# A change to a kernel

A Trainium2 kernel in Tile for eight cores. Each change is traced through the code before it is run; then its result is given, and at the end why.

## The inputs

From the reference program:

~~~python
D_MODEL = 1024
BATCH = 1
SEQ = 256
DEPTH = 2
GRID_W = 64
NA_HEADS = 4
NA_HEAD_DIM = 64
NA_KH = 8
NA_KW = 16
NA_QB = 16
MLA_HEADS = 4
MLA_Q_LORA = 256
MLA_KV_LORA = 128
MLA_NOPE = 64
MLA_ROPE = 32
MLA_V = 64
GQA_HEADS = 8
GQA_KV_HEADS = 2
GQA_HEAD_DIM = 64
N_BRANCHES = 3
FFN_HIDDEN = -(-8 * D_MODEL // (3 * 256)) * 256
Q_BLOCK = 128
ROPE_THETA = 10000.0
AXIAL_THETA = 10000.0
NORM_EPS = 1e-6
N_MOD = 6
kernel_name = "hybrid_na_mla_gqa_encoder"
_drawn_inputs = setup_float32
def setup_float32(seed: int = 0) -> dict:
    key = jax.random.key(0)
    ks = jax.random.split(key, 24)
    f32 = jnp.float32
    def w(k, shape, fan_in):
        return jax.random.normal(k, shape, f32) * fan_in ** -0.5
    def gain(k, shape):
        return 1.0 + 0.02 * jax.random.normal(k, shape, f32)
    L, D = DEPTH, D_MODEL
    return {
        "x": jax.random.normal(ks[0], (BATCH, SEQ, D), f32),
        "c": jax.random.normal(ks[1], (BATCH, D), f32),
        "ada_w": w(ks[2], (L, D, N_MOD * D), D),
        "ada_b": 0.02 * jax.random.normal(ks[3], (L, N_MOD * D), f32),
        "norm_mix_g": gain(ks[4], (L, D)),
        "norm_ffn_g": gain(ks[5], (L, D)),
        "w_in": w(ks[6], (L, D, _in_cols()), D),
        "na_rpb": 0.1 * jax.random.normal(ks[7], (L, NA_HEADS, 2 * NA_KH - 1, 2 * NA_KW - 1), f32),
        "mla_q_norm_g": gain(ks[8], (L, MLA_Q_LORA)),
        "mla_kv_norm_g": gain(ks[9], (L, MLA_KV_LORA)),
        "mla_w_uq": w(ks[10], (L, MLA_Q_LORA, MLA_HEADS * (MLA_NOPE + MLA_ROPE)), MLA_Q_LORA),
        "mla_w_ukv": w(ks[11], (L, MLA_KV_LORA, MLA_HEADS * (MLA_NOPE + MLA_V)), MLA_KV_LORA),
        "gqa_q_norm_g": gain(ks[12], (L, GQA_HEAD_DIM)),
        "gqa_k_norm_g": gain(ks[13], (L, GQA_HEAD_DIM)),
        "w_br_na": w(ks[14], (L, NA_HEADS * NA_HEAD_DIM, D), NA_HEADS * NA_HEAD_DIM),
        "w_br_mla": w(ks[15], (L, MLA_HEADS * MLA_V, D), MLA_HEADS * MLA_V),
        "w_br_gqa": w(ks[16], (L, GQA_HEADS * GQA_HEAD_DIM, D), GQA_HEADS * GQA_HEAD_DIM),
        "w_out": w(ks[17], (L, D, D), D),
        "ffn_w_gate_up": w(ks[18], (L, D, 2 * FFN_HIDDEN), D),
        "ffn_w_down": w(ks[19], (L, FFN_HIDDEN, D), FFN_HIDDEN),
        "final_norm_g": gain(ks[20], (D,)),
    }
def setup_float32(seed=0):
    import zlib
    import numpy as np
    out = dict(_drawn_inputs(seed))
    spreads = {}
    factors = {'norm_mix_g': 6.47,
     'norm_ffn_g': 3.02,
     'na_rpb': 4.574,
     'mla_q_norm_g': 8.0,
     'mla_kv_norm_g': 8.0,
     'gqa_q_norm_g': 8.0,
     'gqa_k_norm_g': 8.0,
     'final_norm_g': 2.969}
    for name, (base, spread) in spreads.items():
        noise = np.random.default_rng([zlib.crc32(name.encode()), seed]).standard_normal(out[name].shape)
        drawn = base * np.exp(spread * noise) if base else spread * noise
        out[name] = __import__('jax').numpy.asarray(drawn.astype(out[name].dtype))
    for name, factor in factors.items():
        out[name] = (out[name] * factor).astype(out[name].dtype)
    return out
def setup_inputs():
    return {k: jnp.asarray(v).astype(jnp.bfloat16) for k, v in setup_float32(0).items()}
~~~

## The kernel

This version passes the check below. Parts that the changes do not touch are left out, as marked.

~~~python
import numpy as np
import ml_dtypes
from concourse import mybir
import concourse.bass as bass
BF = mybir.dt.bfloat16
F16 = mybir.dt.float16
F32 = mybir.dt.float32
ACT = mybir.ActivationFunctionType
ALU = mybir.AluOpType
AX = mybir.AxisListType
ALL8 = ("core_a", "core_b", "hbm")
L, S, D = 2, 256, 1024
FH = 352
EPS = 1e-6
C_QN, C_QG, C_CQ, C_CKV, C_KR, C_KG, C_KN, C_VG, C_VN = 0, 64, 192, 448, 576, 608, 672, 736, 800
WCOLS = 864
XS = 1.0 / 16
def input_shard_spec():
    return {
        "c": (None, ALL8),
        "ada_w": (None, ALL8, None),
        "w_br_na": (None, None, ALL8),
        "w_br_mla": (None, None, ALL8),
        "w_br_gqa": (None, None, ALL8),
        "w_out": (None, None, ALL8),
        "ffn_w_down": (None, None, ALL8),
    }
def _tables():
# ... lines 29 to 33 left out
    def group(pos):
        ang = (pos[:, None].astype(np.float32) * inv[None, :].astype(np.float32)).astype(np.float64)
        c, s = np.cos(ang), np.sin(ang)
        return np.concatenate([c, c], 1), np.concatenate([-s, s], 1)
    ct, st = group(pos_t)
# ... lines 39 to 42 left out
    for half in range(2):
        for tab, kr, gq in ((cos[0], ct, cg), (cos[1], st, sg)):
            for ch in range(2):
                tab[half, :, ch * 96:ch * 96 + 32] = kr[ch * 128:(ch + 1) * 128]
# ... lines 47 to 52 left out
    for half in range(2):
        tr[half, 0:32] = ct[half * 128:(half + 1) * 128].T
        tr[half, 32:64] = st[half * 128:(half + 1) * 128].T
    c = np.arange(64)
    ws = np.clip(c - 8, 0, 48)
    valid = (c[None, :] >= ws[:, None]) & (c[None, :] < ws[:, None] + 16)
    vflip = valid[::-1]
    m = np.tile(vflip, (2, 4)).astype(np.float32)
# ... lines 61 to 69 left out
def kernel(tc, ins, outs):
    nc = tc.nc
    ins = {k: v if isinstance(v, bass.AP) else v[:] for k, v in ins.items()}
    pe, dve, act, pool_e, sp = nc.tensor, nc.vector, nc.scalar, nc.gpsimd, nc.sync
    nat_np, tr_np, mask_np, ij_np = _tables()
# ... lines 75 to 79 left out
    with contextlib.ExitStack() as es:
        cp = es.enter_context(tc.sbuf_pool(name="cp", bufs=1))
        wk = es.enter_context(tc.sbuf_pool(name="wk", bufs=1))
        pp = es.enter_context(tc.psum_pool(name="pp", bufs=1))
        ET = mybir.EngineType
        es.enter_context(tc.manual_schedule(engines={ET.Activation, ET.PE, ET.DVE, ET.Pool, ET.SP}))
        def bank(i, shape, dt=F32, name="bk"):
            return pp.tile(shape, dt, name=name, tag=f"b{i}")
        def dma(out, in_, eng=None):
            in_ = in_ if isinstance(in_, bass.AP) else in_[:]
            (eng or sp).dma_start(out=out, in_=in_)
        def tables(name):
            act.preload_act_table_set(name)
        SILU, LNEXP = "silu_and_others", "natural_log_exp_and_others"
        xn = cp.tile([128, 2, D], BF, name="xn")
# ... lines 95 to 97 left out
        HC = (118, 117, 117)
# ... lines 99 to 103 left out
        ccol = cp.tile([128, 1], BF, name="ccol")
        dma(ccol[:], ins["c"].rearrange("o d -> d o"))
        ij = cp.tile([128, 2, 128], BF, name="ij")
        dma(ij[:], ij_d[:])
        adap = []
        def load_ada(l, q):
            adap.append(cp.tile([128, 2048], BF, name=f"ada{l}{q}", tag="adap", bufs=5))
            n = 1024 if l + q == 0 else 512
            for o in range(0, 2048, n):
                dma(adap[-1][:, o:o + n], ins["ada_w"][l][:, 2048 * q + o:2048 * q + o + n])
        load_ada(0, 0)
        vec = cp.tile([128, 2, 128], BF, name="vec")
# ... lines 116 to 132 left out
        gr = cp.tile([1, 2, L, 64], BF, name="gr")
# ... lines 134 to 137 left out
        ones = cp.tile([128, 512], BF, name="ones")
        dve.memset(ones[:], 1.0)
        ones32 = cp.tile([128, 128], F32, name="ones32")
        dve.memset(ones32[:], 1.0)
        epst = cp.tile([128, 2], F32, name="epst")
        dve.memset(epst[:, 0:1], EPS)
        dve.memset(epst[:, 1:2], EPS * XS * XS)
        def warm(n):
            ps = bank(7, [128, 512])
            for _ in range(n):
                pe.matmul(ps[:], lhsT=ones[:, 0:128], rhs=ones[:], start=True, stop=True)
        warm(9)
        ppid = pe.partition_id()
# ... lines 151 to 154 left out
        def load_attn(l, qs):
            W = ins["w_in"][l].rearrange("(k p) f -> p k f", p=128)
            if wq[l] is None:
                wq[l] = cp.tile([128, 8, WCOLS], BF, name=f"wq{l}")
# ... lines 159 to 171 left out
        def load_v(l):
            W = ins["w_in"][l].rearrange("(k p) f -> p k f", p=128)
            t2 = ins["w_in"][l][:, 1696:1952].rearrange("(k p) (t f) -> p k t f", p=128, t=2)
            w = wq[l]
            for q in range(1 + l):
                ks = slice(4 * q, 4 * q + 4) if l else slice(0, 8)
                dma(w[:, ks, C_VG:C_VG + 64], t2[:, ks, 1, bass.ds(hk * 64, 64)])
                dma(w[:, ks, C_VN:C_VN + 64], W[:, ks, bass.ds(h * 64 + 512, 64)])
        def load_small(l):
            wukv[l] = cp.tile([128, 128], BF, name=f"wukv{l}")
            dma(wukv[l][:], ins["mla_w_ukv"][l][:, bass.ds(h * 128, 128)])
            wuq[l] = cp.tile([128, 2, 96], BF, name=f"wuq{l}")
            dma(wuq[l][:], ins["mla_w_uq"][l].rearrange("(k p) f -> p k f", p=128)[:, :, bass.ds(h * 96, 96)])
            rb[l] = cp.tile([128, 4, 64], BF, name=f"rb{l}")
            rp = ins["na_rpb"]
            for i in range(2):
                src = bass.AP(rp.tensor, l * 1860 + (5 - i) * 31 - 48,
                              [[465, 4], [62, 2], [1, 64], [31, 4], [1, 64]])
                dma(rb[l][64 * i:64 * i + 64],
                    src[bass.ds(h, 1), bass.ds(hh, 1)].rearrange("a b p r c -> (a b p) r c"))
        def load_gate(l):
            wgt[l] = cp.tile([128, 8, 3, 128], BF, name=f"wgt{l}", tag="wgt")
            W = ins["w_in"][l].rearrange("(k p) f -> p k f", p=128)
            for b in range(3):
                for q in range(2):
                    ks = slice(4 * q, 4 * q + 4)
                    dma(wgt[l][:, ks, b], W[:, ks, bass.ds(spid * 128 + (1952 + 1024 * b), 128)])
        def load_out(l):
            wbn[l] = cp.tile([128, 4, 128], BF, name=f"wbn{l}")
            dma(wbn[l][0:64], ins["w_br_na"][l].rearrange("(h p) f -> p h f", p=64))
            dma(wbn[l][64:128], ins["w_br_mla"][l].rearrange("(h p) f -> p h f", p=64))
            wbg[l] = cp.tile([128, 4, 128], BF, name=f"wbg{l}")
            wg_ = ins["w_br_gqa"][l].rearrange("(h p) f -> p h f", p=128)
            for q in range(2):
                dma(wbg[l][:, 2 * q:2 * q + 2], wg_[:, 2 * q:2 * q + 2])
            wo[l] = cp.tile([128, 8, 128], BF, name=f"wo{l}")
            w_ = ins["w_out"][l].rearrange("(k p) f -> p k f", p=128)
            for q in range(4):
                dma(wo[l][:, 2 * q:2 * q + 2], w_[:, 2 * q:2 * q + 2])
        def load_gu(l, qs):
            if wgu[l] is None:
                wgu[l] = cp.tile([128, 8, 2, FH], BF, name=f"wgu{l}", tag="wgu")
            W = ins["ffn_w_gate_up"][l].rearrange("(k p) f -> p k f", p=128)
            for gq in qs:
                g, q = gq // 4, gq % 4
                ks = slice(2 * q, 2 * q + 2)
                dma(wgu[l][:, ks, g], W[:, ks, bass.ds(spid * FH + 2816 * g, FH)])
        def load_down(l):
            wdn[l] = cp.tile([128, 8, 3, 128], BF, name=f"wdn{l}", tag="big3")
            wd = ins["ffn_w_down"][l].rearrange("(r q) f -> r q f", r=8)
            for q in range(4):
                rs_ = slice(2 * q, 2 * q + 2)
                dma(wdn[l][0:117, rs_].rearrange("p r c f -> p r (c f)"),
                    wd[rs_, 0:351].rearrange("r (n c) f -> n r (c f)", c=3))
            dma(wdn[l][117:118, :, 0], wd[:, 351:352].rearrange("r n f -> n r f"))
        load_attn(0, range(2))
        nat = cp.tile([128, 2, 320], F32, name="nat")
        for q in range(2):
            dma(nat[:, q], nat_d[bass.ds(half, 1)].rearrange("o p t c -> (o p) t c")[:, q])
        xo = cp.tile([128, 2, 128], BF, name="xo")
        dma(xo[:], ins["x"][0].rearrange("(t p) d -> p t d", p=128)[:, :, bass.ds(spid * 128, 128)])
        load_small(0)
        trt = cp.tile([128, 128], F32, name="trt")
        dma(trt[64:128, :], tr_d[bass.ds(half, 1)].rearrange("o p c -> (o p) c"))
        mask = cp.tile([128, 2, 64], BF, name="mask")
# ... lines 237 to 241 left out
        def pair(nm, shape, dt=F16):
            return [cp.tile(shape, dt, name=f"{nm}{l}") for l in range(L)]
        XW = 264
        mod0a = cp.tile([128, 8, 16], F32, name="mod0a")
        mod0b = cp.tile([128, 8, 32], F32, name="mod0b")
        mod1a = cp.tile([128, 8, 16], F32, name="mod1a")
        mod1b = cp.tile([128, 8, 32], F32, name="mod1b")
        both = lambda nm, shape: [cp.tile(shape, F16, name=nm)] * L
# ... lines 250 to 253 left out
        h1 = [cp.tile([128, 8, (XW, 256)[u]], F16, name=f"h1{u}") for u in range(2)]
        sall = [cp.tile([8, 256], F32, name=f"sall{i}") for i in range(3)]
        stok = cp.tile([128, 8, 2], F32, name="stok")
        fin = cp.tile([128, 8, 2, 128], F16, name="fin")
        shared = [mod0a, mod0b, mod1a, mod1b, oall[0], mall[0], xall[0]] + [a[0] for a in aall] + h1 + sall + [stok, fin]
        NS = 23
# ... lines 260 to 262 left out
        def gather(dst, src, pat="R p f -> S p R f"):
            s = cc.sems[next(sem_i)]
            inc = cc.remote_dma_broadcast_einops(dst, src, remote_sem=s, repeat=pat)
            cc.wait_inc(s, inc, acquire=[dst])
        def bc(ap_, shape):
            return ap_.broadcast_to(shape)
        def stt(out, in0, scalar, in1, op0, op1, eng=None, **kw):
            (eng or dve).scalar_tensor_tensor(out, in0, scalar, in1, op0, op1, **kw)
        flat = lambda a: a.rearrange("p a b -> p (a b)")
        sc = cp.tile([128, 4], F32, name="sc")
        dve.tensor_scalar(sc[:, 0:1], ccol[:], -80.0, None, ALU.max)
        act.activation(sc[:, 1:2], sc[:, 0:1], ACT.Exp, scale=-1.0)
        dve.tensor_scalar(sc[:, 2:3], sc[:, 1:2], 1.0, None, ALU.add)
        dve.reciprocal(sc[:, 2:3], sc[:, 2:3])
        dve.tensor_tensor(sc[:, 3:4], sc[:, 2:3], ccol[:], ALU.mult)
        cs = cp.tile([128, 2], BF, name="cs")
# ... lines 279 to 281 left out
        id32 = cp.tile([128, 128], F32, name="id32")
        dve.tensor_copy(id32[:], ident)
        ssx = cp.tile([128, 2], F32, name="ssx")
        junk = [wk.tile([128, D], BF, name="junk", tag=("P", "PT")[t]) for t in range(2)]
        act.activation(junk[0][:], xn[:, 0], ACT.Square, accum_out=ssx[:, 0:1])
        act.activation(junk[1][:], xn[:, 1], ACT.Square, accum_out=ssx[:, 1:2])
        xT = [bank(i, [128, 4, 256], BF) for i in range(2)]
        for j in range(8):
            for t in range(2):
                pe.transpose(xT[j // 4][:, j % 4, 128 * t:128 * t + 128], xn[:, t, 128 * j:128 * j + 128], ident)
        def mod_mm(ws, b):
            n = 16 * len(ws)
            ps = bank(b, [128, n, 2])
            for j in range(n):
                pe.matmul(ps[:, j], lhsT=ws[j // 16][:, 128 * (j % 16):128 * (j % 16) + 128], rhs=cs[:],
                          start=True, stop=True)
            return ps
        def mod_send(ps, n, dst):
            m = wk.tile([128, n], F32, name=f"mp{n}")
            dve.tensor_reduce(out=m[:], in_=ps[:], axis=AX.X, op=ALU.add)
            gather(dst[:], m[:])
        mods = pair("mods", [128, 48], F32)
        def mod_sum(src, l, o, n):
            r_ = wk.tile([128, n], F32, name=f"mr{n}")
            dve.tensor_reduce(out=r_[:], in_=src[:].rearrange("p r f -> p f r"), axis=AX.X, op=ALU.add)
            b0 = rows["ada_b"] + 48 * l + o
            dve.tensor_tensor(mods[l][:, o:o + n], r_[:], vt[:, b0:b0 + n], ALU.add)
        ps_m = mod_mm(adap[0:1], 3)
        mod_send(ps_m, 16, mod0a)
        dg32 = cp.tile([128, 2, 128], F32, name="dg32")
        for t in range(2):
            dve.tensor_scalar(dg32[:, t], id32[:], ssx[:, t:t + 1], None, ALU.mult)
        ps_s = bank(4, [128, 256])
        pe.matmul(ps_s[:], lhsT=ones32[:], rhs=flat(dg32[:]), start=True, stop=True)
        lnx = wk.tile([128, 256], F32, name="lnr")
        act.activation(lnx[:], ps_s[:], ACT.Ln, bias=epst[:, 0:1], scale=1.0 / D)
        R0 = wk.tile([128, 256], F32, name="Rf", tag="Rf")
        act.activation(R0[:], lnx[:], ACT.Exp, scale=-0.5)
        vps = bank(2, [128, 2, 128], BF)
        for i in range(2):
            pe.transpose(vps[:, i], vec[:, i], ident)
        vt = cp.tile([128, 256], F32, name="vt")
        dve.tensor_copy(vt[:], flat(vps[:]))
        id16 = cp.tile([128, 128], F16, name="id16")
        dve.tensor_copy(id16[:], ident)
        warm(8)
        grow = [None] * L
        def prep_gain(l):
            grow[l] = cp.tile([1, 2, 320], BF, name=f"grow{l}")
            g_ = grow[l]
            pool_e.memset(g_[:], 1.0)
            for q in range(2):
                for (o, n, src) in ((32, 1, 1), (128, 1, 1), (192, 2, 0)):
                    for p_ in range(2 if q else 1):
                        i_ = gr[:, src, l]
                        o_ = g_[:, q, o:o + 64 * n].rearrange("o (n c) -> o n c", n=n)
# ... lines 338 to 344 left out
        A0 = cp.tile([128, 8], F32, name="A0")
        stt(A0[:], mods[0][:, 8:16], 1.0, vt[:, rows["mix"]:rows["mix"] + 8], ALU.add, ALU.mult)
        h0 = [cp.tile([128, 8, 256], F16, name=f"h0{u}") for u in range(2)]
        hf = cp.tile([128, 8, 256], F32, name="hf", tag="big3")
        for j in range(8):
            stt(hf[:, j], xT[j // 4][:, j % 4], A0[:, j:j + 1], R0[:], ALU.mult, ALU.mult)
            act.activation(h0[0][:, j], hf[:, j], ACT.Identity, bias=mods[0][:, j:j + 1])
        for j in range(8):
            if j != 6:
                stt(h0[1][:, j], hf[:, j], mods[0][:, j:j + 1], h0[0][:, j], ALU.add, ALU.subtract)
            else:
                pool_e.tensor_scalar(hf[:, j], hf[:, j], mods[0][:, j:j + 1], None, ALU.add)
                pool_e.tensor_tensor(h0[1][:, j], hf[:, j], h0[0][:, j], ALU.subtract)
        Aown, gown = [[None, None] for _ in range(L)], [[None, None] for _ in range(L)]
        def own_cols_a():
            Aown[1][0] = cp.tile([128, 1], F32, name="Aown10")
            g0 = rows["mix"] + 8
            t_ = wk.tile([128, 8], F32, name="aown")
            stt(t_[:], mods[1][:, 8:16], 1.0, vt[:, g0:g0 + 8], ALU.add, ALU.mult)
            dve.tensor_scalar(Aown[1][0][:], t_[:, bass.ds(dpid, 1)], XS, None, ALU.mult)
        def own_cols(l, i):
            b = 24 * i
            if i == 1:
                Aown[l][i] = cp.tile([128, 1], F32, name=f"Aown{l}{i}")
                g0 = rows[("mix", "ffn")[i]] + 8 * l
                t_ = wk.tile([128, 8], F32, name="aown")
                stt(t_[:], mods[l][:, b + 8:b + 16], 1.0, vt[:, g0:g0 + 8], ALU.add, ALU.mult)
                dve.tensor_scalar(Aown[l][i][:], t_[:, bass.ds(dpid, 1)], XS, None, ALU.mult)
            gown[l][i] = cp.tile([128, 1], F32, name=f"gown{l}{i}")
            dve.tensor_scalar(gown[l][i][:], mods[l][:, b + 16:b + 24][:, bass.ds(dpid, 1)],
                              0.5 if i == 0 else 1.0, None, ALU.mult)
        btok = cp.tile([128, WCOLS], F32, name="btok")
        bb = cp.tile([128, 8, 128], F16, name="bb")
        def attn_bias_rows():
            dve.tensor_copy(bb[:], bc(mods[1][:, 0:8].unsqueeze(2), [128, 8, 128]))
            dve.tensor_scalar(h1[0][:, :, 256:257], mods[1][:, 0:8].unsqueeze(2), 0.5, None, ALU.mult)
        def ffn_bias(l):
            dve.tensor_copy(xall[l][:, :, 256:257], mods[l][:, 24:32].unsqueeze(2))
        def attn_bias_tok(a, n, b):
            ps = bank(b, [128, n])
            def mm(ks):
                for k in ks:
                    pe.matmul(ps[:], lhsT=bb[:, k], rhs=wq[1][:, k, a:a + n], start=k == 0, stop=k == 7)
            return mm, lambda: dve.tensor_copy(btok[:, a:a + n], ps[:])
        cosg, sing, wuqg, wukvg, rbm = ([None] * L for _ in range(5))
        def prep_tab(l, b):
            tabs = []
            for q in range(2):
                ps = bank(b + q, [128, 320])
                pe.matmul(ps[:], lhsT=ones[0:1, 0:128], rhs=grow[l][:, q], start=True, stop=True)
                t_ = cp.tile([128, 320], F32, name=f"tab{l}{q}")
                dve.tensor_tensor(t_[:], ps[:], nat[:, q], ALU.mult)
                tabs.append(t_)
            cosg[l], sing[l] = tabs
        def prep_w(l):
            wukvg[l] = cp.tile([128, 128], F32, name=f"wukvg{l}")
            r = rows["mkv"] + l
            pool_e.tensor_scalar(wukvg[l][:], wukv[l][:], vt[:, r:r + 1], None, ALU.mult)
            wuqg[l] = cp.tile([128, 2, 128], F32, name=f"wuqg{l}")
            sc_ = 96.0 ** -0.5
            for k in range(2):
                g = vt[:, rows["mq"] + 2 * l + k:rows["mq"] + 2 * l + k + 1]
                pool_e.tensor_scalar(wuqg[l][:, k, 0:96], wuq[l][:, k], g, sc_, ALU.mult, ALU.mult)
                for p_ in range(2):
                    pool_e.tensor_copy(wuqg[l][:, k, 96 + 16 * p_:112 + 16 * p_],
                                       wuqg[l][:, k, 80 - 16 * p_:96 - 16 * p_])
        def prep_mask(l):
            rbm[l] = cp.tile([128, 256], BF, name=f"rbm{l}")
            t_ = wk.tile([128, 256], BF, name="rbt")
            mk = lambda i: bc(mask[:, i].unsqueeze(1), [128, 4, 64])
            t3 = t_[:].rearrange("p (r c) -> p r c", r=4)
            pool_e.tensor_tensor(t3, rb[l][:], mk(0), ALU.mult)
            pool_e.tensor_tensor(rbm[l][:].rearrange("p (r c) -> p r c", r=4), t3, mk(1), ALU.add)
        def rstd_tile(sa, b):
            ps = bank(b, [128, 256])
            pe.matmul(ps[:], lhsT=ones32[0:8, :], rhs=sa[:], start=True, stop=True)
            l_ = wk.tile([128, 256], F32, name="lnr")
            act.activation(l_[:], ps[:], ACT.Ln, bias=epst[:, 1:2], scale=XS * XS / D)
            r_ = wk.tile([128, 256], F32, name="Rf", tag="Rf")
            act.activation(r_[:], l_[:], ACT.Exp, scale=-0.5)
            return r_
        def rstd_tok(sa, own, b):
            ps = bank(b, [128, 2])
            for t in range(2):
                pe.matmul(ps[:, t:t + 1], lhsT=sa[:, 128 * t:128 * t + 128], rhs=ones32[0:8, 0:1], start=True, stop=True)
            l_ = wk.tile([128, 2], F32, name="lnt")
            act.activation(l_[:], ps[:, 0:2], ACT.Ln, bias=epst[:, 1:2], scale=XS * XS / D)
            r_ = wk.tile([128, 3], F32, name="rtok")
            act.activation(r_[:, 0:2], l_[:], ACT.Exp, scale=-0.5)
            if own:
                dve.tensor_copy(r_[:, 2:3], r_[:, bass.ds(dhalf, 1)])
            return r_
        xres = cp.tile([128, 256], F32, name="xres")
        def attention(l, H, sa):
            w = wq[l]
            own = bass.ds(phalf, 128)
            chunk = [slice(0, 128), slice(128, 256)]
            pc = [bank(2, [128, 288]), bank(3, [128, 288])]
            po = bank(5, [128, 448])
            lhs = lambda u, k, i: H[u][:, k, own] if i == 2 else H[u][:, k, chunk[i]]
            out = (pc[0], pc[1], po)
            cols = (slice(448, 736), slice(448, 736), slice(0, 448))
            lo = ((0, 224), (0, 224), (64, 448))
            order = [(k, i) for k in range(8) for i in range(3)] if l == 0 else [(k, i) for i in range(3) for k in range(8)]
            for k, i in order:
                pe.matmul(out[i][:], lhsT=lhs(0, k, i), rhs=w[:, k, cols[i]], start=k == 0, stop=False)
            R = None
            if l == 0:
                prep_tab(0, 6)
                xps = bank(4, [128, 2, 128], BF)
                for t in range(2):
                    pe.transpose(xps[:, t], xo[:, t], ident)
                dve.tensor_copy(xres[:], flat(xps[:]))
                prep_w(0)
                prep_mask(0)
            def lo_mm(i, ks=range(8)):
                for k in ks:
                    a, b = lo[i]
                    pe.matmul(out[i][:, a:b], lhsT=lhs(1, k, i), rhs=w[:, k, cols[i].start + a:cols[i].start + b],
                              start=False, stop=k == 7)
# ... lines 465 to 467 left out
            lo_mm(1)
            def ev(out, in_, r, col):
                n = in_.shape[-1]
                if l > 0:
                    stt(out, in_, rt[:, r:r + 1], btok[:, col:col + n], ALU.mult, ALU.add)
                else:
                    dve.tensor_copy(out, in_)
            def evs(out, in_, r):
                if l > 0:
                    act.activation(out, in_, ACT.Copy, scale=rt[:, r:r + 1])
                else:
                    act.copy(out, in_)
            T = wk.tile([128, 320], F32, name="T", tag="T")
            ckv = wk.tile([128, 2, 128], F32, name="ckv", tag="ckv")
            K2 = wk.tile([128, 2, 128], F32, name="K2", tag="K2")
            KG = wk.tile([128, 2, 128], F32, name="KG", tag="KG")
            cq = wk.tile([128, 256], F32, name="cq", tag="cq")
            qn = wk.tile([128, 64], F32, name="qn")
            vv = wk.tile([128, 2, 128], F16, name="vv")
            st = wk.tile([128, 8], F32, name="st")
            rs = wk.tile([128, 8], F32, name="rs")
            rs2 = wk.tile([128, 4], F32, name="rs2")
            lnst = wk.tile([128, 8], F32, name="lnst")
            j1 = wk.tile([128, 256], F32, name="j1")
            j2 = wk.tile([128, 64], F32, name="j2")
            ra = wk.tile([128, 320], F32, name="ra", tag="ra")
            rbb = wk.tile([128, 320], F32, name="rbb", tag="rbb")
            v4 = lambda x, a, b: x[:, a:b].rearrange("p (g a b) -> p g a b", a=2, b=16)
            def rope_sin(a, b):
                for q in range(2):
                    pool_e.tensor_tensor(v4(rbb, a, b)[:, :, q], v4(T, a, b)[:, :, 1 - q], v4(sing[l], a, b)[:, :, q],
                                         ALU.mult)
            dve.memset(rs[:, 4:5], 1.0)
            ktmp = wk.tile([128, 2, 64], F32, name="ktmp")
            for t in range(2):
                o = 96 * t
                s2 = slice(2 * t, 2 * t + 2)
                ev(ckv[:, t], pc[t][:, 0:128], t, C_CKV)
                act.activation(j1[:, 0:128], ckv[:, t], ACT.Square, scale=128.0 ** -0.5,
                               accum_out=st[:, 2 * t + 1:2 * t + 2])
                ev(T[:, o:o + 96], pc[t][:, 128:224], t, C_KR)
                rope_sin(o, o + 96)
                kg = T[:, o + 32:o + 96]
                stt(j2[:], kg, 1.0 / 64, kg, ALU.mult, ALU.mult, accum_out=st[:, 2 * t:2 * t + 1])
                act.activation(lnst[:, s2], st[:, s2], ACT.Ln, bias=epst[:, 0:1])
                act.activation(rs2[:, s2], lnst[:, s2], ACT.Exp, scale=-0.5)
                evs(K2[:, t, 0:64], pc[t][:, 224:288], t)
                dve.tensor_tensor(ra[:, o:o + 96], T[:, o:o + 96], cosg[l][:, o:o + 96], ALU.mult)
# ... lines 516 to 518 left out
            for t in range(2):
# ... lines 520 to 522 left out
                dve.tensor_scalar(KG[:, t].rearrange("p (a b) -> p a b", a=2),
                                  bc(ktmp[:, t].unsqueeze(1), [128, 2, 64]), rs2[:, 2 * t:2 * t + 1], None, ALU.mult)
            p_t, p_k2, p_kg = (bank(b_, [128, 2, 128]) for b_ in (0, 1, 6))
            def k_transposes(t):
                pe.transpose(p_t[:, t], ckv[:, t], id32[:])
                pe.transpose(p_k2[:, t], K2[:, t], id32[:])
                pe.transpose(p_kg[:, t], KG[:, t], id32[:])
# ... lines 530 to 533 left out
            ckvT = wk.tile([128, 256], F32, name="ckvT")
            act.copy(ckvT[:], flat(p_t[:]))
            ev(T[:, 192:320], po[:, 64:192], 2, C_QG)
            rope_sin(192, 320)
            ev(cq[:], po[:, 192:448], 2, C_CQ)
            ev(qn[:], po[:, 0:64], 2, C_QN)
            p_k = bank(2, [64, 256])
            pe.matmul(p_k[:], lhsT=wukvg[l][:, 0:64], rhs=ckvT[:], start=True, stop=True)
            act.activation(j1[:], cq[:], ACT.Square, scale=1.0 / 16, accum_out=st[:, 5:6])
            p_cq = bank(3, [128, 3, 128])
            for i in range(2):
                pe.transpose(p_cq[:, i], cq[:, 128 * i:128 * i + 128], id32[:])
            pe.transpose(p_cq[0:64, 2], qn[:], id32[:])
            dve.tensor_tensor(ra[:, 192:320], T[:, 192:320], cosg[l][:, 192:320], ALU.mult)
            knT = wk.tile([64, 256], F32, name="knT", tag="knT")
            dve.tensor_copy(knT[:], flat(p_k2[0:64]))
            qr = wk.tile([128, 128], F32, name="qr")
            dve.tensor_tensor(qr[:], ra[:, 192:320], rbb[:, 192:320], ALU.add)
            cqT = wk.tile([128, 2, 128], F32, name="cqT")
            kfT = wk.tile([128, 256], F32, name="kfT", tag="kfT")
            kgT = wk.tile([128, 256], F32, name="kgT", tag="kgT")
            qfT = wk.tile([128, 128], F32, name="qfT")
            qnT = wk.tile([64, 128], F32, name="qnT")
            qgT = wk.tile([128, 128], F32, name="qgT")
            act.mul(qnT[:], p_cq[0:64, 2], 0.125)
            act.copy(cqT[:], p_cq[:, 0:2])
            act.copy(kfT[64:128], flat(p_k2[64:128]))
            act.copy(kgT[:], flat(p_kg[:]))
            p_q2 = bank(5, [128, 128])
            pe.transpose(p_q2[:], qr[:], id32[:])
            p_s = [bank(b_, [128, 256]) for b_ in (7, 0, 3, 1)]
            pe.matmul(p_s[0][:], lhsT=jblk, rhs=rbm[l][:], start=True, stop=False)
            pe.matmul(p_s[0][:], lhsT=qnT[:], rhs=knT[:], start=False, stop=True)
            dve.tensor_copy(qgT[:], p_q2[:])
            dve.tensor_copy(kfT[0:64], p_k[:])
            p_q = bank(4, [128, 128])
            for i in range(2):
                pe.matmul(p_q[:], lhsT=wuqg[l][:, i], rhs=cqT[:, i], start=i == 0, stop=i == 1)
            dve.tensor_tensor(qfT[64:128], p_q[64:128], trt[64:128], ALU.mult)
            act.copy(qfT[0:64], p_q[0:64])
            for i in range(2):
                pe.matmul(p_s[2 + i][:], lhsT=qgT[64 * i:64 * i + 64], rhs=kgT[64 * i:64 * i + 64], start=True, stop=True)
            pe.matmul(p_s[1][:], lhsT=qfT[:], rhs=kfT[:], start=True, stop=True)
            pv = bank(4, [128, 3, 128])
            for t in range(2):
                for k in range(8):
                    pe.matmul(pv[:, t], lhsT=H[0][:, k, chunk[t]], rhs=w[:, k, 736:864], start=k == 0, stop=k == 7)
            for t in range(2):
                pe.matmul(pv[:, 2, 64 * t:64 * t + 64], lhsT=ckvT[:, 128 * t:128 * t + 128], rhs=wukvg[l][:, 64:128],
                          start=True, stop=True)
            GW = 257 if l else 256
            pgs = [bank(b_, [128, GW]) for b_ in (6, 7, 4)]
            ps_b = mod_mm(adap[1:3] if l == 0 else adap[4:6], 5)
            def gate_mm(b, ks=range(8)):
                for k in ks:
                    pe.matmul(pgs[b][:], lhsT=wgt[l][:, k, b], rhs=H[0][:, k, 0:GW], start=k == 0, stop=k == 7)
            for i in range(2):
                qg = T[:, 192 + 64 * i:256 + 64 * i]
                stt(j2[:], qg, 1.0 / 64, qg, ALU.mult, ALU.mult, accum_out=st[:, 6 + i:7 + i])
            act.activation(lnst[:, 5:8], st[:, 5:8], ACT.Ln, bias=epst[:, 0:1])
            act.activation(rs[:, 5:8], lnst[:, 5:8], ACT.Exp, scale=-0.5)
            P = wk.tile([128, 4, 256], F16, name="P", tag="P")
            sums = wk.tile([128, 4], F32, name="sums")
            mx = wk.tile([128, 4], F32, name="mx")
            nb = wk.tile([128, 4], F32, name="nb")
            rsu = wk.tile([128, 4], F32, name="rsu")
            PT = wk.tile([128, 4, 2, 128], F16, name="PT", tag="PT")
            vm = wk.tile([128, 2, 64], F16, name="vm")
            p_pt = [bank(b_, [128, 2, 2, 128], F16) for b_ in (2, 3, 6)]
            def smax(i):
                dve.tensor_reduce(out=mx[:, i:i + 1], in_=p_s[i][:], axis=AX.X, op=ALU.max)
                stt(nb[:, i:i + 1], mx[:, i:i + 1], -1.0, rs[:, 4 + i:5 + i], ALU.mult, ALU.mult)
                act.activation(P[:, i], p_s[i][:], ACT.Exp, bias=nb[:, i:i + 1], scale=rs[:, 4 + i:5 + i],
                               accum_out=sums[:, i:i + 1])
            def snorm(i):
                dve.reciprocal(rsu[:, i:i + 1], sums[:, i:i + 1])
                dve.tensor_scalar(P[:, i], P[:, i], rsu[:, i:i + 1], None, ALU.mult)
                for t in range(2):
                    pe.transpose(ppt[i][:, t], P[:, i, 128 * t:128 * t + 128], id16[:])
            ppt = {0: p_pt[0][:, 0], 2: p_pt[0][:, 1], 3: p_pt[1][:, 0], 1: p_pt[2][:, 0]}
            smax(0)
            smax(2)
            smax(3)
            smax(1)
            snorm(0)
            snorm(2)
            snorm(3)
            snorm(1)
            act.copy(PT[:, 0], ppt[0])
            act.copy(PT[:, 2], ppt[2])
            for t in range(2):
                ev(vv[:, t], pv[:, t], t, C_VG)
            act.copy(PT[:, 3], ppt[3])
            act.copy(flat(vm[:]), pv[:, 2])
            dve.tensor_copy(PT[:, 1], ppt[1])
            if l > 0:
                R = rstd_tile(sa, 1)
            p_o = bank(0, [128, 2, 128])
            V = [lambda t: vv[:, t, 64:128], lambda t: vm[:, t], lambda t: vv[:, t, 0:64], lambda t: vv[:, t, 0:64]]
            for i in (0, 2, 3, 1):
                for t in range(2):
                    pe.matmul(p_o[64 * (i % 2):64 * (i % 2) + 64, i // 2], lhsT=V[i](t), rhs=PT[:, i, t],
                              start=t == 0, stop=t == 1)
            oT = wk.tile([128, 2, 128], F16, name="oT")
            dve.tensor_copy(oT[:], p_o[:])
            gather(oall[l][:].rearrange("p r a b -> p r (a b)"), flat(oT[:]))
            gate_mm(0)
            if l == 0:
                hold(oT[0:1, 0, 0:1])
                load_gu(0, range(6))
            tables(SILU)
            mod_send(ps_b, 32, (mod0b, mod1b)[l])
            gate_mm(1)
            gate_mm(2)
            gb = wk.tile([128, 3], F32, name="gb")
            out = []
            for b in range(3):
                t_ = wk.tile([128, 256], F32, name=f"gate{b}")
                if l > 0:
                    g_ = wk.tile([128, 256], F32, name="graw", bufs=2)
                    dve.tensor_copy(gb[:, b:b + 1], pgs[b][:, 256:257])
                    dve.tensor_tensor(g_[:], pgs[b][:, 0:256], R[:], ALU.mult)
                    act.activation(t_[:], g_[:], ACT.Tanh, bias=gb[:, b:b + 1], scale=0.5)
                else:
                    act.activation(t_[:], pgs[b][:], ACT.Tanh, scale=0.5)
                out.append(t_)
            return out
        def pre_scale(a, l, i):
            xA = wk.tile([128, 256], F32, name="xA")
            gA = wk.tile([128, 1], F32, name="gA")
            dve.tensor_scalar(xA[:], xres[:], a, None, ALU.mult)
            dve.tensor_scalar(gA[:], gown[l][i][:], a, None, ALU.mult)
            return lambda out, ps: stt(out, ps, gA[:, 0:1], xA[:], ALU.mult, ALU.add)
        def add_res(l, i, ps):
            stt(xres[:], ps, gown[l][i][:, 0:1], xres[:], ALU.mult, ALU.add)
        def squares():
            sq = wk.tile([128, 256], F32, name="sq")
            act.activation(sq[:], xres[:], ACT.Square)
            ps = bank(6, [1, 256])
            pe.matmul(ps[:], lhsT=ones32[:, 0:1], rhs=sq[:], start=True, stop=True)
            row = wk.tile([1, 256], F32, name="ssrow", bufs=2)
            act.copy(row[:], ps[:])
            return row
        load_out(0)
        load_small(1)
        load_ada(1, 0)
        holds = cp.tile([1, 8], F16, name="holds")
        holdf = cp.tile([1, 1], F32, name="holdf")
        def hold32(t):
            dma(holdf[:], t)
        hold_i = iter(range(8))
        def hold(t):
            i = next(hold_i)
            dma(holds[:, i:i + 1], t)
        H, sa = h0, None
        for l in range(L):
            gt = attention(l, H, sa)
            if l == 0:
                prep_gain(1)
                gfin = cp.tile([128, 1], F32, name="gfin")
                f0 = rows["fin"]
                dve.tensor_scalar(gfin[:], vt[:, f0:f0 + 8][:, bass.ds(dpid, 1)], XS, None, ALU.mult)
            O = oall[l]
            p_n, p_m, p_g = bank(2, [128, 256]), bank(3, [128, 256]), bank(5, [128, 256])
            for hd in range(4):
                pe.matmul(p_n[:], lhsT=wbn[l][0:64, hd], rhs=O[0:64, 2 * hd:2 * hd + 2, 0, :], start=hd == 0, stop=hd == 3)
            for hd in range(4):
                pe.matmul(p_m[:], lhsT=wbn[l][64:128, hd], rhs=O[64:128, 2 * hd:2 * hd + 2, 0, :], start=hd == 0, stop=hd == 3)
            for hd in range(4):
                pe.matmul(p_g[:], lhsT=wbg[l][:, hd], rhs=O[:, 2 * hd:2 * hd + 2, 1, :], start=hd == 0, stop=hd == 3)
            ms = []
            for b, p_ in enumerate((p_n, p_m, p_g)):
                m_ = wk.tile([128, 256], F32, name=f"mg{b}", tag=("ckv", "K2", "cq")[b])
                stt(m_[:], gt[b][:], 1.0, p_[:], ALU.add, ALU.mult)
                ms.append(m_)
                if b == 1:
                    m01 = wk.tile([128, 256], F32, name="m01", tag="KG")
                    dve.tensor_tensor(m01[:], ms[0][:], ms[1][:], ALU.add)
            mg = wk.tile([128, 256], F16, name="mg")
# ... lines 713 to 715 left out
            if l == 0:
# ... lines 717 to 722 left out
                ffn_bias(0)
                mod_send(mod_mm(adap[3:4], 0), 16, mod1a)
                warm(8)
            else:
                mod_sum(mod1b, 1, 16, 32)
                for i in range(2):
# ... lines 729 to 731 left out
            scaled = pre_scale(Aown[l][1][:, 0:1], l, 0)
            p_y = bank(2, [128, 256])
            for r in range(8):
                pe.matmul(p_y[:], lhsT=wo[l][:, r], rhs=mall[l][:, r], start=r == 0, stop=r == 7)
            xa = wk.tile([128, 256], F16, name="xa")
# ... lines 737 to 742 left out
            if l == 0:
# ... lines 744 to 749 left out
                warm(5)
            else:
                warm(8)
            X = xall[l]
            R = None
            bk = ((0, 1), (2, 5), (0, 1))
            p_d = bank(3, [128, 256])
            for c in range(3):
                n = HC[c]
                pg, pu = bank(bk[c][0], [128, 257]), bank(bk[c][1], [128, 257])
                bgu = wk.tile([128, 2], F32, name="bgu", bufs=3)
                for p_, g in ((pg, 0), (pu, 1)):
                    for k in range(8):
                        pe.matmul(p_[0:n], lhsT=wgu[l][:, k, g, c::3], rhs=X[:, k, 0:257], start=k == 0, stop=k == 7)
                    if R is None:
                        R = rstd_tile(sall[2 * l], 4)
                        tables(SILU)
                tg = wk.tile([128, 256], F32, name="tg", tag=("kfT", "knT", "kgT")[c])
                dve.tensor_copy(bgu[0:n, 0:1], pg[0:n, 256:257])
                dve.tensor_tensor(tg[0:n], pg[0:n, 0:256], R[0:n], ALU.mult)
                sl = wk.tile([128, 256], F32, name="sl", bufs=2)
                act.activation(sl[0:n], tg[0:n], ACT.Silu, bias=bgu[0:n, 0:1])
                tu = wk.tile([128, 256], F32, name="tu", tag=("T", "ra", "rbb")[c])
                act.copy(bgu[0:n, 1:2], pu[0:n, 256:257])
                dve.tensor_tensor(tu[0:n], pu[0:n, 0:256], R[0:n], ALU.mult)
                a_ = wk.tile([128, 256], F16, name=f"act{c}")
                stt(a_[0:n], tu[0:n], bgu[0:n, 1:2], sl[0:n], ALU.add, ALU.mult)
                gather(aall[c][l][0:n], a_[0:n])
            tables(LNEXP)
            if l == 0:
# ... lines 780 to 785 left out
            def down(c):
                n = HC[c]
                for r in range(8):
                    pe.matmul(p_d[:], lhsT=wdn[l][0:n, r, c], rhs=aall[c][l][0:n, r],
                              start=c == 0 and r == 0, stop=c == 2 and r == 7)
            down(0)
            down(1)
            if l == 0:
                warm(1)
            else:
                warm(3)
            scaled = pre_scale(Aown[1][0][:, 0:1] if l == 0 else gfin[:, 0:1], l, 1)
            down(2)
            if l == 0:
                xs = wk.tile([128, 2, 256], F16, name="xs")
# ... lines 801 to 803 left out
                add_res(0, 1, p_d[:])
                stt(xs[:, 1], xres[:], A1, xs[:, 0], ALU.mult, ALU.subtract)
                hold(xs[0:1, 1, 0:1])
                load_gate(1)
# ... lines 808 to 822 left out
        sq = wk.tile([128, 256], F32, name="sq")
        act.activation(sq[:], xres[:], ACT.Square)
        xg = wk.tile([128, 256], F16, name="xg")
        scaled(xg[:], p_d[:])
        ps_s = bank(6, [128, 2])
        for t in range(2):
            pe.matmul(ps_s[:, t:t + 1], lhsT=sq[:, 128 * t:128 * t + 128], rhs=ones32[:, 0:1], start=True, stop=True)
        sst = wk.tile([128, 2], F32, name="sst")
        act.copy(sst[:], ps_s[:])
        gather(stok[:], sst[:])
        p_f = bank(0, [128, 2, 128], F16)
        for t in range(2):
            pe.transpose(p_f[:, t], xg[:, 128 * t:128 * t + 128], id16[:])
        yf = wk.tile([128, 256], F16, name="yf")
        dve.tensor_copy(yf[:], flat(p_f[:]))
        gather(fin[:].rearrange("p r t f -> p r (t f)"), yf[:])
        ssum = wk.tile([128, 2], F32, name="ssum")
        dve.tensor_reduce(out=ssum[:], in_=stok[:].rearrange("p r t -> p t r"), axis=AX.X, op=ALU.add)
        rt = wk.tile([128, 2], F32, name="rtf")
        act.activation(ssum[:], ssum[:], ACT.Ln, bias=epst[:, 1:2], scale=XS * XS / D)
        act.activation(rt[:], ssum[:], ACT.Exp, scale=-0.5)
        for t in range(2):
            ob = wk.tile([128, 8, 128], BF, name=f"ob{t}", tag=("P", "PT")[t])
            dve.tensor_scalar(ob[:], fin[:, :, t], rt[:, t:t + 1], None, ALU.mult)
            dma(outs[0][0][128 * t:128 * t + 128, :], ob[:].rearrange("p r f -> p (r f)"), sp if t == 0 else act)
~~~

## The check

Each version is built for the chip and then run in the instruction-level simulator with its race detector on. The run must end, and the outputs must be finite and agree with the reference within bounds. A version can fail by a data race, a semaphore race, a deadlock, NaN or inf, wrong values, a read of memory that it has not written, or a refusal by the build. The simulator fills memory that was never written with NaN and refuses most reads of bytes that still belong to an earlier tile. Tile gives a tile its slot at its first write; tiles of one tag take their slots in the order in which the code first writes them, while other ready work may be reordered; a deadlock over slots is found when the kernel is built. The race detector takes semaphore waits and drains, with what follows from them, as order. Queue order serves between TensorE's matmuls and transposes, except in the row-tile case below; on another engine it does not order a compute instruction's write after an earlier compute instruction's read, whatever the distance. It also counts as data races, when nothing orders them, two engines on one PSUM bank and 32-partition quadrant, reads included; two matmuls from different row tiles of one tiling mode into one bank and quadrant; and two Pool instructions in which different Q7 cores both read or both write the same 16 partitions, the cores being counted from each operand's start partition. A wait on an engine's compute instruction covers its earlier compute instructions. Most reads of SBUF or PSUM bytes last written under another tensor's name are refused, padding included.

## Change 1, to the kernel above

~~~diff
--- before.py
+++ after.py
@@ -289,10 +289,11 @@
         for j in range(8):
             for t in range(2):
                 pe.transpose(xT[j // 4][:, j % 4, 128 * t:128 * t + 128], xn[:, t, 128 * j:128 * j + 128], ident)
-        def mod_mm(ws, b):
+        def mod_mm(ws, b, js=None, ps=None):
             n = 16 * len(ws)
-            ps = bank(b, [128, n, 2])
-            for j in range(n):
+            if ps is None:
+                ps = bank(b, [128, n, 2])
+            for j in js or range(n):
                 pe.matmul(ps[:, j], lhsT=ws[j // 16][:, 128 * (j % 16):128 * (j % 16) + 128], rhs=cs[:],
                           start=True, stop=True)
             return ps
@@ -549,6 +550,9 @@
             dve.tensor_copy(knT[:], flat(p_k2[0:64]))
             qr = wk.tile([128, 128], F32, name="qr")
             dve.tensor_tensor(qr[:], ra[:, 192:320], rbb[:, 192:320], ALU.add)
+            for i in range(2):
+                qg = T[:, 192 + 64 * i:256 + 64 * i]
+                stt(j2[:], qg, 1.0 / 64, qg, ALU.mult, ALU.mult, accum_out=st[:, 6 + i:7 + i])
             cqT = wk.tile([128, 2, 128], F32, name="cqT")
             kfT = wk.tile([128, 256], F32, name="kfT", tag="kfT")
             kgT = wk.tile([128, 256], F32, name="kgT", tag="kgT")
@@ -559,6 +563,8 @@
             act.copy(cqT[:], p_cq[:, 0:2])
             act.copy(kfT[64:128], flat(p_k2[64:128]))
             act.copy(kgT[:], flat(p_kg[:]))
+            act.activation(lnst[:, 5:8], st[:, 5:8], ACT.Ln, bias=epst[:, 0:1])
+            act.activation(rs[:, 5:8], lnst[:, 5:8], ACT.Exp, scale=-0.5)
             p_q2 = bank(5, [128, 128])
             pe.transpose(p_q2[:], qr[:], id32[:])
             p_s = [bank(b_, [128, 256]) for b_ in (7, 0, 3, 1)]
@@ -566,6 +572,20 @@
             pe.matmul(p_s[0][:], lhsT=qnT[:], rhs=knT[:], start=False, stop=True)
             dve.tensor_copy(qgT[:], p_q2[:])
             dve.tensor_copy(kfT[0:64], p_k[:])
+            P = wk.tile([128, 4, 256], F16, name="P", tag="P")
+            sums = wk.tile([128, 4], F32, name="sums")
+            mx = wk.tile([128, 4], F32, name="mx")
+            nb = wk.tile([128, 4], F32, name="nb")
+            rsu = wk.tile([128, 4], F32, name="rsu")
+            PT = wk.tile([128, 4, 2, 128], F16, name="PT", tag="PT")
+            vm = wk.tile([128, 2, 64], F16, name="vm")
+            p_pt = [bank(b_, [128, 2, 2, 128], F16) for b_ in (2, 3, 6)]
+            def smax(i):
+                dve.tensor_reduce(out=mx[:, i:i + 1], in_=p_s[i][:], axis=AX.X, op=ALU.max)
+                stt(nb[:, i:i + 1], mx[:, i:i + 1], -1.0, rs[:, 4 + i:5 + i], ALU.mult, ALU.mult)
+                act.activation(P[:, i], p_s[i][:], ACT.Exp, bias=nb[:, i:i + 1], scale=rs[:, 4 + i:5 + i],
+                               accum_out=sums[:, i:i + 1])
+            smax(0)
             p_q = bank(4, [128, 128])
             for i in range(2):
                 pe.matmul(p_q[:], lhsT=wuqg[l][:, i], rhs=cqT[:, i], start=i == 0, stop=i == 1)
@@ -582,49 +602,37 @@
                 pe.matmul(pv[:, 2, 64 * t:64 * t + 64], lhsT=ckvT[:, 128 * t:128 * t + 128], rhs=wukvg[l][:, 64:128],
                           start=True, stop=True)
             GW = 257 if l else 256
-            pgs = [bank(b_, [128, GW]) for b_ in (6, 7, 4)]
-            ps_b = mod_mm(adap[1:3] if l == 0 else adap[4:6], 5)
+            pgs = [bank(b_, [128, GW]) for b_ in (7, 6, 4)]
+            mws = adap[1:3] if l == 0 else adap[4:6]
+            ps_b = mod_mm(mws, 5, range(16))
             def gate_mm(b, ks=range(8)):
                 for k in ks:
                     pe.matmul(pgs[b][:], lhsT=wgt[l][:, k, b], rhs=H[0][:, k, 0:GW], start=k == 0, stop=k == 7)
-            for i in range(2):
-                qg = T[:, 192 + 64 * i:256 + 64 * i]
-                stt(j2[:], qg, 1.0 / 64, qg, ALU.mult, ALU.mult, accum_out=st[:, 6 + i:7 + i])
-            act.activation(lnst[:, 5:8], st[:, 5:8], ACT.Ln, bias=epst[:, 0:1])
-            act.activation(rs[:, 5:8], lnst[:, 5:8], ACT.Exp, scale=-0.5)
-            P = wk.tile([128, 4, 256], F16, name="P", tag="P")
-            sums = wk.tile([128, 4], F32, name="sums")
-            mx = wk.tile([128, 4], F32, name="mx")
-            nb = wk.tile([128, 4], F32, name="nb")
-            rsu = wk.tile([128, 4], F32, name="rsu")
-            PT = wk.tile([128, 4, 2, 128], F16, name="PT", tag="PT")
-            vm = wk.tile([128, 2, 64], F16, name="vm")
-            p_pt = [bank(b_, [128, 2, 2, 128], F16) for b_ in (2, 3, 6)]
-            def smax(i):
-                dve.tensor_reduce(out=mx[:, i:i + 1], in_=p_s[i][:], axis=AX.X, op=ALU.max)
-                stt(nb[:, i:i + 1], mx[:, i:i + 1], -1.0, rs[:, 4 + i:5 + i], ALU.mult, ALU.mult)
-                act.activation(P[:, i], p_s[i][:], ACT.Exp, bias=nb[:, i:i + 1], scale=rs[:, 4 + i:5 + i],
-                               accum_out=sums[:, i:i + 1])
             def snorm(i):
                 dve.reciprocal(rsu[:, i:i + 1], sums[:, i:i + 1])
                 dve.tensor_scalar(P[:, i], P[:, i], rsu[:, i:i + 1], None, ALU.mult)
                 for t in range(2):
                     pe.transpose(ppt[i][:, t], P[:, i, 128 * t:128 * t + 128], id16[:])
             ppt = {0: p_pt[0][:, 0], 2: p_pt[0][:, 1], 3: p_pt[1][:, 0], 1: p_pt[2][:, 0]}
-            smax(0)
             smax(2)
             smax(3)
             smax(1)
+            act.copy(flat(vm[:]), pv[:, 2])
+            if l == 0:
+                for t in range(2):
+                    act.copy(vv[:, t], pv[:, t])
             snorm(0)
             snorm(2)
+            mod_mm(mws, 5, range(16, 32), ps_b)
             snorm(3)
+            gate_mm(0, range(2))
             snorm(1)
+            if l > 0:
+                for t in range(2):
+                    ev(vv[:, t], pv[:, t], t, C_VG)
             act.copy(PT[:, 0], ppt[0])
             act.copy(PT[:, 2], ppt[2])
-            for t in range(2):
-                ev(vv[:, t], pv[:, t], t, C_VG)
             act.copy(PT[:, 3], ppt[3])
-            act.copy(flat(vm[:]), pv[:, 2])
             dve.tensor_copy(PT[:, 1], ppt[1])
             if l > 0:
                 R = rstd_tile(sa, 1)
@@ -637,7 +645,7 @@
             oT = wk.tile([128, 2, 128], F16, name="oT")
             dve.tensor_copy(oT[:], p_o[:])
             gather(oall[l][:].rearrange("p r a b -> p r (a b)"), flat(oT[:]))
-            gate_mm(0)
+            gate_mm(0, range(2, 8))
             if l == 0:
                 hold(oT[0:1, 0, 0:1])
                 load_gu(0, range(6))
@@ -697,7 +705,6 @@
             p_n, p_m, p_g = bank(2, [128, 256]), bank(3, [128, 256]), bank(5, [128, 256])
             for hd in range(4):
                 pe.matmul(p_n[:], lhsT=wbn[l][0:64, hd], rhs=O[0:64, 2 * hd:2 * hd + 2, 0, :], start=hd == 0, stop=hd == 3)
-            for hd in range(4):
                 pe.matmul(p_m[:], lhsT=wbn[l][64:128, hd], rhs=O[64:128, 2 * hd:2 * hd + 2, 0, :], start=hd == 0, stop=hd == 3)
             for hd in range(4):
                 pe.matmul(p_g[:], lhsT=wbg[l][:, hd], rhs=O[:, 2 * hd:2 * hd + 2, 1, :], start=hd == 0, stop=hd == 3)
@@ -770,7 +777,7 @@
                 sl = wk.tile([128, 256], F32, name="sl", bufs=2)
                 act.activation(sl[0:n], tg[0:n], ACT.Silu, bias=bgu[0:n, 0:1])
                 tu = wk.tile([128, 256], F32, name="tu", tag=("T", "ra", "rbb")[c])
-                act.copy(bgu[0:n, 1:2], pu[0:n, 256:257])
+                dve.tensor_copy(bgu[0:n, 1:2], pu[0:n, 256:257])
                 dve.tensor_tensor(tu[0:n], pu[0:n, 0:256], R[0:n], ALU.mult)
                 a_ = wk.tile([128, 256], F16, name=f"act{c}")
                 stt(a_[0:n], tu[0:n], bgu[0:n, 1:2], sl[0:n], ALU.add, ALU.mult)
~~~

### Trace

1. The hunks, in the diff's order.
 - `mod_mm`: new `js`, `ps` arguments; the tile in tag `b{b}` can be filled in two calls.
 - The two `stt(j2[:], ...)` for `st[:, 6:8]` move up behind `qr`.
 - `Ln`/`Exp` for `rs[:, 5:8]` move up behind the `kgT` copy.
 - `P`, `sums`, `mx`, `nb`, `rsu`, `PT`, `vm`, `p_pt` (banks 2, 3, 6) and `smax` move up; `smax(0)` now precedes `p_q`.
 - `pgs` takes banks (7, 6, 4) in place of (6, 7, 4); `mod_mm` into bank 5 is split 0..15 and 16..31.
 - The `vm` and `vv` evacuations move; layer 0's `vv` goes to ScalarE; the second `mod_mm` half and `gate_mm(0, range(2))` enter between the `snorm` calls.
 - `gate_mm(0, range(2, 8))` replaces the whole group after the gather.
 - `p_n` and `p_m` matmuls alternate per `hd`.
 - `bgu[0:n, 1:2]` is copied by VectorE instead of ScalarE.

2. `mod_mm`. With `ws` of two tiles, `n` = 32 and `ps` is [128, 32, 2] fp32, 256 bytes. The first call runs j = 0..15 on `ws[0]`; the second runs j = 16, columns 0:128 of `ws[1]`, up to j = 31, columns 1920:2048. Both ranges are truthy, so `js or range(n)` takes them. The older calls give neither argument and run all j. Each column pair is one matmul with `start=True, stop=True`. Does j = 16's start damage j = 0..15? The Trainium skill's PSUM page states that `first_mm` clears bits over the bank and not data, and nothing accumulates here afterwards. All 32 pairs are written before `mod_send(ps_b, 32, ...)` reduces them. In layer 1 the tiles are `adap[4:6]`, as before. That closes.

3. The moved `stt` pair reads `T[:, 192:320]`, written by `ev(T[:, 192:320], po[:, 64:192], 2, C_QG)` earlier on VectorE. Do later lines alter T before the old place? Between old and new places none of the printed lines writes T. `j2` is scratch. `st[:, 5:6]` comes from ScalarE's `act.activation(j1[:], cq[:], ACT.Square, ...)`, also earlier. The moved `Ln` reads `st[:, 5:8]`, so all three columns are written. `rs[:, 5:8]` is produced before `smax(2)`, `smax(3)` and `smax(1)`, which use columns 6, 7 and 5. The activation tables are the same: the next `tables(SILU)` still follows the softmax, and the earlier `Ln`/`Exp` of the key loop use the same set.

4. `smax(0)` early. It reads `p_s[0]` (bank 7), finished by `pe.matmul(p_s[0][:], lhsT=qnT[:], rhs=knT[:], start=False, stop=True)` above it; `rs[:, 4:5]` comes from `dve.memset(rs[:, 4:5], 1.0)`. `mx`, `nb` and `sums` column 0 are written before use. `P` takes its slot at `smax(0)`'s Exp: the previous holder of tag `P` is `junk` in layer 0 and the old `P` in layer 1, whose last readers are the transposes of layer 0. Both lie far above, so no holder is still to be used.
 Could the three queues wait in a ring? VectorE: `qgT`, `kfT`, reduce, `nb`, then `qfT[64:128]`. ScalarE: `kgT`, Ln, Exp, Exp of `smax(0)`, then `qfT[0:64]`. TensorE: `p_q2`, `p_s[0]`, then `p_q`. The Exp needs `nb`, which needs `p_s[0]`, which needs `qnT` and `knT`, both earlier. `p_q` needs only `cqT` and `wuqg`. Every need points upwards; no ring.

5. The later bank holders in one attention call, banks 2 to 7, by first write and last read.
 - Bank 2: `p_k` (last read `kfT[0:64]`), `p_pt[0]` from `snorm(0)`, then `p_n`.
 - Bank 3: `p_cq` (read by `qnT`, `cqT`), `p_s[2]` (last read in `smax(2)`), `p_pt[1]` from `snorm(3)`, then `p_m`.
 - Bank 4: `p_q`, `pv`, then `pgs[2]`. `pv`'s readers, `vm` and `vv`, precede `gate_mm(2)` on both branches.
 - Bank 5: `p_q2` (read by `qgT`), `ps_b`, then `p_g`; `mod_send` reads `ps_b` in between.
 - Bank 6: `p_kg`, `p_pt[2]` from `snorm(1)`, then `pgs[1]` at `gate_mm(1)`. The read `dve.tensor_copy(PT[:, 1], ppt[1])` stands before that.
 - Bank 7: `p_s[0]`, then `pgs[0]` at `gate_mm(0, range(2))`; both readers of `p_s[0]` are in `smax(0)`.
 Had `pgs[0]` stayed in bank 6, its first write would have come before `snorm(1)`; the swap makes the order legal. Creating `p_pt` earlier takes no slot until its first write. No tile is used after its successor's first write.

6. The split gate group. Trip k = 0 starts bank 7, k = 1 adds; then come `snorm(1)` (bank 6), in layer 1 `rstd_tile(sa, 1)` (bank 1), and `p_o` (bank 0); then k = 2..7, with stop at 7. Does any `first_mm` reach bank 7 in that span? `warm` uses bank 7 but is not called there. By the same PSUM page the zero region is one bank, so the bits survive and k = 2 adds. Bank 1's `p_s[3]` was last read by `smax(3)`, and bank 0's `p_s[1]` by `smax(1)`. Operands: `H[0]` was used by `pv` already. `wgt[0]`'s load call is in a left-out line; every printed gap that could hold it inside or before attention lies above the new place. `wgt[1]` is loaded by `load_gate(1)` in layer 0's body.

7. `vv`. Layer 0: `act.copy(vv[:, t], pv[:, t])` casts fp32 PSUM to F16 SBUF, legal for ScalarE, with the values the plain copy gave. Layer 1 keeps `ev` with `btok`; its `rt` comes from left-out lines above, already used by the key loop. In layer 1 ScalarE reads `pv[:, 2]` while VectorE reads `pv[:, t]`: is that a bank conflict? Both are instructions on one PSUM tile, and the generated dependencies serialize two engines on one bank. `vv` and `vm` are complete before the `p_o` matmuls. `PT` is filled by four copies, each after its transposes; ScalarE's `vm`/`vv` wait only on `pv`, which TensorE finishes before the transposes.

8. `p_n` and `p_m` alternating. `p_n` contracts partitions 0:64, `p_m` 64:128: two row tiles. The conflict needs one bank and quadrant; these go to banks 2 and 3. Each bank sees its own start at `hd` 0 and stop at 3, and the other's start clears only its own bank. Each consumer waits on its own `hd` 3 matmul. `O` is acquired by the gather before either.

9. `dve.tensor_copy(bgu[0:n, 1:2], pu[0:n, 256:257])`: fp32 PSUM to SBUF, one input, legal. The reader is VectorE's own `stt` with that pointer scalar. The Trainium skill's VectorE page warns that DRAIN does not make a same-engine read-after-write safe; for the check a wait or an explicit drain is needed. `bgu` is a tracked tile, so that wait is generated. ScalarE's Silu reads column 0, a different column.

10. Cross-core traffic: the order of `gather` calls is unchanged (`oall`, then `mod_send`), so the semaphore sequence and `NS` hold. The reuse of `oall` in layer 1 still follows the merge gathers that depend on `p_n`, `p_m` and `p_g`. No tile has grown.

11. Weighing. No fault followed from any step. The riskiest new access is the gate group opened in bank 7 with k = 0, 1 and left open over other matmuls; it closes because `pgs = [bank(b_, [128, GW]) for b_ in (7, 6, 4)]` puts it behind `smax(0)`'s last read and no intervening matmul enters bank 7. The remaining doubt lies in left-out lines. The forecast is a pass.

Verdict before the run: it passes the check (chance of passing: 90 in 100).

### Result

The version passed the check.

## Why change 1 passed

A near version deadlocked:

~~~text
concourse.bass_interp.DeadlockException: Deadlock detected!
Tile bk_554 (needed by I-649, InstMatmult from kernel.py::615) is waiting for a slot of tag 'b6' of pool 'pp' (bufs=1); all of that tag's slots are held by bk_585.
If the tiles on a line above must be live at the same time, raise bufs= for their tag or give some of them another tag.
Core 0, ins I-650, InstMatmult from kernel.py::615 deadlocked waiting for instruction I-649, InstMatmult from kernel.py::615 to start in instruction I-650
Core 0, ins I-654, InstTensorCopy from kernel.py::636 deadlocked waiting for instruction I-650, InstMatmult from kernel.py::615 to complete in instruction I-654
[cut]
~~~

From that version to this one:

~~~diff
--- before.py
+++ after.py
@@ -603,5 +603,5 @@
                           start=True, stop=True)
             GW = 257 if l else 256
-            pgs = [bank(b_, [128, GW]) for b_ in (6, 7, 4)]
+            pgs = [bank(b_, [128, GW]) for b_ in (7, 6, 4)]
             mws = adap[1:3] if l == 0 else adap[4:6]
             ps_b = mod_mm(mws, 5, range(16))
~~~

The easiest break is PSUM tag `b6`, which has one slot, because `pp` is built with `bufs=1`. `gate_mm(0, range(2))` now writes `pgs[0]` before `snorm(1)`, and `gate_mm(0, range(2, 8))` writes it again after the gather. `snorm(1)` first writes `p_pt[2]`, whose bank in `(2, 3, 6)` is 6.

With `pgs` in `(6, 7, 4)`, as in the near version, `pgs[0]` takes `b6` first and stays live for k = 2..7. Those matmuls stand behind the transposes of `snorm(1)`, which need the same slot. The message shows this: `bk_554`, wanted by I-649, waits for `bk_585`. The quoted place 615 counts to `pe.transpose(ppt[i][:, t], ...)` from the hunk header. So `bk_554` is `p_pt[2]`, created earlier than `pgs`, and `bk_585` is likely `pgs[0]`. I-654 counts to `dve.tensor_copy(PT[:, 1], ppt[1])`, waiting for the transpose I-650.

The line that prevents it is `pgs = [bank(b_, [128, GW]) for b_ in (7, 6, 4)]`. Bank 7's holder `p_s[0]` is last read in `smax(0)`. Bank 6 passes to `pgs[1]` only at `gate_mm(1)`, after `PT[:, 1]` is copied.

The rule, that a tile gets its slot at first write, in code order within a tag, comes from the stated check; the message confirms it. In the old kernel `(6, 7, 4)` was safe because the whole `gate_mm(0)` followed the `PT[:, 1]` copy.

The trace in hindsight. The forecast was right. Step 5 decided it: it names the order that `pgs[0]` in bank 6 would give and calls the swap what makes it legal, and the near version's run confirms that. Step 6 adds why the open group in bank 7 survives until k = 7. Step 6 on the load of `wgt[0]` and step 10 on the merge gathers rest partly on left-out lines; the pass settles both for the simulator. It also settles the split `mod_mm`, the ScalarE copies of `vv` and the alternating `p_n` and `p_m`, in the simulator only; on a chip, not run.

To carry over. When an accumulation group is split so that part of it moves ahead of other TensorE work, list the one-slot PSUM tag it holds and check that no tile first written between the two parts shares that tag.
